# A change to a kernel

A Trainium2 kernel in raw Bass. Each change is traced through the code before it is run; then its result is given, and at the end why.

## The inputs

From the reference program:

~~~python
D_MODEL = 1024
BATCH = 1
SEQ = 4096
DEPTH = 1
D_MIX = D_MODEL
D_POOL = D_MIX // 2
D_MLSTM = D_MIX - D_POOL
POOL_WINDOWS = (2, 4, 8, 16)
N_POOL_GROUPS = len(POOL_WINDOWS)
POOL_GROUP_DIM = D_POOL // N_POOL_GROUPS
N_HEADS = 4
HEAD_DIM = D_MLSTM // N_HEADS
CONV_WIDTH = 4
CHUNK = 128
EPS = 1e-6
OFF_U = 0
OFF_ZP = OFF_U + D_POOL
OFF_Q = OFF_ZP + D_POOL
OFF_K = OFF_Q + D_MLSTM
OFF_V = OFF_K + D_MLSTM
OFF_O = OFF_V + D_MLSTM
OFF_ZM = OFF_O + D_MLSTM
OFF_G = OFF_ZM + D_MLSTM
D_IN_PROJ = OFF_G + 2 * N_HEADS
kernel_name = "hymba_pool_mlstm_adaln_block"
_drawn_inputs = setup_inputs
def setup_inputs(seed: int = 0) -> dict:
    key = jax.random.key(seed)
    ks = jax.random.split(key, 16)
    nrm = jax.random.normal
    f32 = jnp.float32
    x = nrm(ks[0], (BATCH, SEQ, D_MODEL), f32)
    c = nrm(ks[1], (BATCH, D_MODEL), f32)
    norm_g = 1.0 + 0.02 * nrm(ks[2], (DEPTH, D_MODEL), f32)
    w_ada = 0.5 * D_MODEL ** -0.5 * nrm(ks[3], (DEPTH, D_MODEL, 3 * D_MODEL), f32)
    b_ada = 0.01 * nrm(ks[4], (DEPTH, 3 * D_MODEL), f32)
    w_in = D_MODEL ** -0.5 * nrm(ks[5], (DEPTH, D_MODEL, D_IN_PROJ), f32)
    b_igate = 0.1 * nrm(ks[6], (DEPTH, N_HEADS), f32)
    b_fgate = jnp.linspace(3.0, 6.0, N_HEADS, dtype=f32)[None, :] + 0.1 * nrm(ks[7], (DEPTH, N_HEADS), f32)
    b_gates = jnp.concatenate([b_igate, b_fgate], axis=-1)
    conv_w = 0.5 * nrm(ks[8], (DEPTH, CONV_WIDTH, 2 * D_MLSTM), f32)
    conv_b = 0.02 * nrm(ks[9], (DEPTH, 2 * D_MLSTM), f32)
    w_pool = POOL_GROUP_DIM ** -0.5 * nrm(ks[10], (DEPTH, N_POOL_GROUPS, POOL_GROUP_DIM, POOL_GROUP_DIM), f32)
    ls_pool = 1.0 + 0.1 * nrm(ks[11], (DEPTH, D_POOL), f32)
    mh_norm_g = 1.0 + 0.02 * nrm(ks[12], (DEPTH, D_MLSTM), f32)
    w_out = D_MIX ** -0.5 * nrm(ks[13], (DEPTH, D_MIX, D_MODEL), f32)
    final_g = 1.0 + 0.02 * nrm(ks[14], (D_MODEL,), f32)
    return {"x": x, "c": c, "norm_g": norm_g, "w_ada": w_ada, "b_ada": b_ada,
            "w_in": w_in, "b_gates": b_gates, "conv_w": conv_w, "conv_b": conv_b,
            "w_pool": w_pool, "ls_pool": ls_pool, "mh_norm_g": mh_norm_g,
            "w_out": w_out, "final_g": final_g}
def setup_inputs(seed=0):
    import zlib
    import numpy as np
    out = dict(_drawn_inputs(seed))
    spreads = {}
    factors = {'norm_g': 8.0,
     'b_ada': 8.0,
     'conv_b': 64.0,
     'ls_pool': 3.945,
     'mh_norm_g': 64.0,
     'final_g': 8.827,
     'conv_w': 3.968}
    for name, (base, spread) in spreads.items():
        noise = np.random.default_rng([zlib.crc32(name.encode()), seed]).standard_normal(out[name].shape)
        drawn = base * np.exp(spread * noise) if base else spread * noise
        out[name] = __import__('jax').numpy.asarray(drawn.astype(out[name].dtype))
    for name, factor in factors.items():
        out[name] = (out[name] * factor).astype(out[name].dtype)
    return out
~~~

## The kernel

This version passes the check below. Parts that the changes do not touch are left out, as marked.

~~~python
from contextlib import ExitStack
import numpy as np
import concourse.bass as bass
from concourse import mybir
F32 = mybir.dt.float32
F32R = mybir.dt.float32r
BF16 = mybir.dt.bfloat16
ALU = mybir.AluOpType
ACT = mybir.ActivationFunctionType
AX = mybir.AxisListType
P = 128
D = 1024
KT = D // P
SEQ = 4096
BLK = 512
NB = SEQ // BLK
NC = BLK // P
NH = 4
# ... lines 19 to 21 left out
OFF_U, OFF_ZP, OFF_Q, OFF_K, OFF_V, OFF_O, OFF_ZM, OFF_G = (512 * i for i in range(8))
# ... lines 23 to 27 left out
V_UNITS = KT
V_HELD = 4
UNITS = V_UNITS + 2 * 24
TILE_UNITS = V_UNITS + 32
# ... lines 32 to 37 left out
SLOT = 1152
WV = 512 + 8
V_LO = SLOT // 2
PREPS = 8
# ... lines 42 to 44 left out
C_NG, C_C, C_BA, C_CW, C_CB, C_LS, C_MG, C_END = 0, 8, 16, 40, 72, 80, 84, 88
K_ID, K_TRI, K_BIG, K_END = 0, 128, 256, 384
K_COR = 15 * NH
TASK = {}
# ... lines 49 to 57 left out
OFFSET = {"q": OFF_Q, "k": OFF_K, "z": OFF_ZM, "o": OFF_O, "u": OFF_U, "zp": OFF_ZP}
# ... lines 59 to 70 left out
    return u[n - 1] if n else None
# ... lines 72 to 79 stand in the diff
          w_out, final_g, consts, out):
    ring_at, _ = nc.bump_sbuf(LOW * SLOT * 4)
    mixp_at, _ = nc.bump_sbuf(2 * NH * BLK * 4)
    wo_at, _ = nc.bump_sbuf(2 * KT * D * 4)
    with ExitStack() as ctx:
# ... lines 85 to 88 left out
        def sem(name):
            return ctx.enter_context(nc.semaphore(name))
        hT_hi, hT_lo = sb("hT_hi", [P, KT, BLK], F32R), sb("hT_lo", [P, KT, BLK], F32R)
        ada_raw = nc.alloc_sbuf_tensor_at("sb_ada_raw", [P, 8, KT, 256], F32, offset=wo_at)
        gate_raw = nc.alloc_sbuf_tensor_at("sb_gate_raw", [P, KT, D], F32, offset=wo_at)
# ... lines 94 to 100 left out
        w_kept = nc.dram_tensor("w_kept", [UNITS, P, SLOT], F32, kind="Internal").ap()
        mixp_hi = nc.alloc_sbuf_tensor_at("sb_mixp_hi", [P, NH, BLK], F32R, offset=mixp_at)
        mixp_lo = nc.alloc_sbuf_tensor_at("sb_mixp_lo", [P, NH, BLK], F32R, offset=mixp_at + NH * BLK * 4)
        mixm_hi, mixm_lo = sb("mixm_hi", [P, 2, NH, P], F32R), sb("mixm_lo", [P, 2, NH, P], F32R)
        qT, kT, oz = sb("qT", [P, NH, BLK]), sb("kT", [P, NH, BLK]), sb("oz", [P, NH, BLK])
# ... lines 106 to 115 left out
        cmem = sb("cmem", [P, NH, P + 1])
# ... lines 117 to 122 stand in the diff
        cst = sb("cst", [P, K_END])
        warm = sb("warm", [P, NH, 15])
        par = sb("par", [P, C_END])
        gain, shift = sb("gain", [P, KT]), sb("shift", [P, KT])
        silu_c = sb("silu_c", [P, KT])
# ... lines 128 to 148 left out
        o_sq, o_var, o_rs = sb("o_sq", [P, 2]), sb("o_var", [P, 2]), sb("o_rs", [P, 2])
        mhalf = sb("mhalf", [P, NH])
        acc = [bank("acc0"), bank("acc1")]
        sco = bank("sco")
# ... lines 153 to 158 stand in the diff
        fold_turned = k_w
        ident, tri, bigm = cst[:, K_ID:K_ID + P], cst[:, K_TRI:K_TRI + P], cst[:, K_BIG:K_BIG + P]
# ... lines 161 to 167 stand in the diff
        wout_scaled, wout_hi_done, wout_lo_done = sem("wout_scaled"), sem("wout_hi_done"), sem("wout_lo_done")
        w_loaded = [sem(f"w_loaded{i}") for i in range(RING)]
        w_hi_done, w_lo_done, w_used = sem("w_hi_done"), sem("w_lo_done"), sem("w_used")
# ... lines 171 to 175 left out
        x_sq_done, x_var_done, x_rs_done, x_scaled = sem("x_sq_done"), sem("x_var_done"), sem("x_rs_done"), sem("x_scaled")
        x_T, h_full, h_hi, h_lo = sem("x_T"), sem("h_full"), sem("h_hi"), sem("h_lo")
# ... lines 178 to 182 left out
        fold_loaded = [sem("fold_loaded0"), sem("fold_loaded1")]
        fold_T, fold_T_copied, fold_mm = sem("fold_T"), sem("fold_T_copied"), sem("fold_mm")
        fold_hi, fold_lo = sem("fold_hi"), sem("fold_lo")
        fold_kept = [sem("fold_kept0"), sem("fold_kept1")]
# ... lines 187 to 191 left out
        v_done, v_copied_act, v_copied_dve = sem("v_done"), sem("v_copied_act"), sem("v_copied_dve")
# ... lines 193 to 199 left out
        stored = [sem("stored0"), sem("stored1")]
        o_sq_done, o_var_done, o_rs_done, o_ready = (
            sem("o_sq_done"), sem("o_var_done"), sem("o_rs_done"), sem("o_ready"))
        dve_step = sem("dve_step")
        block = ctx.enter_context(nc.Block())
        gate_sum = x_in[:, 1, :]
        w_in_v = w_in[0].rearrange("(k p) n -> p k n", p=P)
        w_ada_v = w_ada[0].rearrange("(k p) n -> p k n", p=P)
        def reach(eng, sem, value):
            if not (isinstance(value, int) and value <= 0):
                eng.wait_ge(sem, value)
# ... lines 211 to 232 left out
        def chunk(j):
            return slice(P * j, P * j + P)
# ... lines 235 to 237 left out
        def _(sp):
# ... lines 239 to 245 left out
            def load_raw(m, b=0):
                slot_free(b, m)
                if before(m) in (KEEP_FIRST if b == 0 else KEEP_SECOND):
                    kept_wait(before(m))
                if m < V_UNITS:
                    src, dst = w_in_v[:, m, OFF_V:OFF_V + 512], w_raw[:, slot(m), V_LO:V_LO + 512]
                    sp.dma_start(w_raw[:, slot(m), V_LO + 512:V_LO + WV],
                                 w_in_v[:, m, OFF_G:OFF_G + 8]).then_inc(wg_loaded[m], 16)
                else:
                    name, i = TILES[(m - V_UNITS) // 2]
                    half = (m - V_UNITS) % 2
                    off = OFFSET[name] + P * i
                    src = w_in_v[:, 4 * half:4 * half + 4, off:off + P]
                    dst = w_raw[:, slot(m), 512:1024].rearrange("p (k n) -> p k n", n=P)
                sp.dma_start(dst, src).then_inc(w_loaded[slot(m)], 16)
            def keep_w(m, b=0):
                sp.wait_ge(w_lo_done, split_no(b, m) + 1)
                sp.dma_start(both(w_kept[m], m), both(w_split[:, slot(m), :], m).bitcast(F32)).then_inc(w_kept_done[slot(m)], 16)
            def load_w(b, m):
                slot_free(b, m)
# ... lines 266 to 282 stand in the diff
                    sp.wait_ge(x_T, nb * PREPS + (2 * c - 2))
                elif c >= 2:
                    sp.wait_ge(x_sq_done, c - 1)
# ... lines 286 to 296 stand in the diff
            for at, src in ((C_NG, norm_g[0].rearrange("(t p) -> t p", p=P)), (C_C, c[0].rearrange("(t p) -> t p", p=P)),
                            (C_BA, b_ada[0].rearrange("(t p) -> t p", p=P)),
# ... lines 299 to 302 left out
                sp.dma_start(rows[at:at + src.shape[0], :], src).then_inc(par_loaded, 16)
            def load_ada(g):
                half, pair = g % 2, g // 2
# ... lines 306 to 329 stand in the diff
            sp.dma_start(fg[:, :], final_g.partition_broadcast(P)).then_inc(fg_loaded, 16)
            def one_block(b, last, first=False, second=False):
                wout_units = {V_UNITS + 2 * k + 8: k for k in range(KT)} if first else {}
                if first:
                    keep_w(0)
                    keep_w(1)
                for m in range(V_UNITS if first else LOW, UNITS):
# ... lines 337 to 342 stand in the diff
                            f = U_UNITS.index(m)
                            if before(m) in KEEP_FIRST:
                                kept_wait(before(m))
                            sp.wait_ge(fold_kept[f % 2], 32 * (f // 2 + 1))
# ... lines 347 to 358 stand in the diff
                        if m in KEEP_SECOND:
                            load_raw(m, 1)
                        else:
                            if before(m) in KEEP_SECOND:
# ... lines 363 to 394 left out
                load_res(b, 3)
# ... lines 396 to 404 stand in the diff
        @block.tensor
        def _(pe):
            def split3(dst, st_hi, st_lo, mv_hi, mv_lo, start, stop):
# ... lines 408 to 410 left out
            def prep(nb, p, src=x_in):
                c, half = p // 2, p % 2
# ... lines 413 to 419 left out
                last.then_inc(x_T, 1)
            pe.wait_ge(cst_loaded, 16)
            pe.wait_ge(par_loaded, 16 * 7)
            pe.transpose(acc[0][:, 0:P], hm[:, 0, :], ident).then_inc(par_T, 1)
            def ada(s):
                for g in (2 * s, 2 * s + 1):
                    pe.wait_ge(ada_loaded[g], 16)
                    for t in range(2):
                        dst = acc[1][:, 2 * g + t:2 * g + t + 1]
                        for k in range(ADA_SUMMED, KT):
                            pe.matmul(dst, ada_raw[:, g, k, chunk(t)], silu_c[:, k:k + 1], start=k == ADA_SUMMED, stop=False)
                        if t == 0:
# ... lines 432 to 444 stand in the diff
                pe.wait_ge(v_copied_act, 1)
                for n in range(KT):
                    dst = kv[n // 4][:, chunk(n % 4)]
# ... lines 448 to 452 left out
            def one_block(b, last_block, first=False, second=False):
# ... lines 454 to 477 left out
                def v_part(k, chunks):
                    w_wait(k)
                    left, right = slice(0, 256), slice(256, WV)
                    for j in chunks:
                        st_hi, st_lo = hT_hi[:, k, chunk(j)], hT_lo[:, k, chunk(j)]
                        split3(v_left[j], st_hi, st_lo, wv_hi[:, k, left], wv_lo[:, k, left],
                               k == 0 and j % 2 == 0, k == KT - 1 and j % 2 == 1)
                        last = split3(v_right[j][:, 0:WV - 256], st_hi, st_lo, wv_hi[:, k, right],
                                      wv_lo[:, k, right], k == 0, k == KT - 1)
# ... lines 487 to 502 stand in the diff
                    reach(pe, sco_free, b * S_USES)
# ... lines 504 to 506 left out
                    pe.wait_ge(h_lo, b * PREPS + PREPS)
# ... lines 508 to 519 left out
                def fold_product(f):
                    pe.wait_ge(fold_T_copied, f + 1)
                    if f:
                        pe.wait_ge(fold_lo, f)
                    for i in range(4):
                        last = pe.matmul(num[1][:, chunk(i)], fold_turned[:, i, :], wpool[:, f // 2, :], start=True, stop=True)
# ... lines 526 to 532 stand in the diff
                        pe.wait_ge(lf_ready, b + 1)
# ... lines 534 to 606 left out
                def out_m(i):
                    j, cols = i // 2, slice(512 * (i % 2), 512 * (i % 2) + 512)
                    dst = acc_wait("out", i)
                    if first and i == 0:
                        pe.wait_ge(wout_lo_done, KT)
                    if i % 2 == 0:
                        pe.wait_ge(m_lo, b * NC + (j + 1))
                    for h in range(NH):
                        split3(dst[:, :], mixm_hi[:, j % 2, h, :], mixm_lo[:, j % 2, h, :],
                               wo_hi[:, NH + h, cols], wo_lo[:, NH + h, cols], h == 0, False)
                def out_p(i):
                    j, cols = i // 2, slice(512 * (i % 2), 512 * (i % 2) + 512)
                    dst = acc[TASK["out", i] % 2]
# ... lines 620 to 625 left out
                def prep_next(p):
                    if not last_block:
                        if p == 0:
# ... lines 629 to 637 stand in the diff
                    out_p(i)
                    if i == 1:
                        hm_transposed(3)
                    if i in (2, 4, 6):
# ... lines 642 to 650 stand in the diff
            def split_w(m, b=0):
                if m not in (RAW_NO if b == 0 else KEEP_SECOND):
                    return
                act.wait_ge(w_loaded[slot(m)], 16 * (b * SLOT_LOADS[slot(m)] + RANK[m] + 1))
                if m < V_UNITS:
                    act.wait_ge(wg_loaded[m], 16)
                hi, lo = halves(m)
                act.activation(w_split[:, slot(m), hi], w_raw[:, slot(m), lo], ACT.Copy).then_inc(w_hi_done, 1)
# ... lines 659 to 662 left out
            def prep_hi(nb, p):
                act.wait_ge(h_full, nb * PREPS + (p + 1))
                act.activation(hT_hi[:, 4 * (p % 2):4 * (p % 2) + 4, chunk(p // 2)], full[p % 2][:, :, :],
                               ACT.Copy).then_inc(h_hi, 1)
            act.wait_ge(par_ready, 1)
            act.activation(tanh[:, 0:KT], par[:, C_C:C_C + KT], ACT.Tanh, scale=0.5).then_inc(c_tanh, 1)
            act.wait_ge(silu_c_ready, 1)
            def scale_first(c):
# ... lines 671 to 690 stand in the diff
            def one_block(b, last_block, first=False, second=False):
# ... lines 692 to 705 left out
                        act.wait_ge(acc_free[t % 2], b * (TASKS // 2) + (t // 2 + 1))
# ... lines 707 to 715 stand in the diff
                act.activation(g_e[:, :], g_abs[:, :], ACT.Exp, scale=-1.0).then_inc(g_exp_done, 1)
# ... lines 717 to 725 stand in the diff
                                   bias=mp_col[:, :]).then_inc(inter_row_ready, 1)
# ... lines 727 to 729 left out
                def fold_turn(f):
                    act.wait_ge(fold_T, f + 1)
                    if f:
# ... lines 733 to 738 stand in the diff
                        act.wait_ge(fold_kept[f % 2], 32 * (f // 2))
                    act.activation(mixm_hi[:, f % 2, :, :], num[1][:, :].rearrange("p (k n) -> p k n", n=P),
# ... lines 741 to 746 stand in the diff
                    if name in "qk":
# ... lines 748 to 776 left out
                    if first and 0 <= t - FOLD_TILE - 1 < 2 * NH:
# ... lines 778 to 783 stand in the diff
                        last = act.activation(junk[:, chunk(h)], hm[:, h, :], ACT.Square, accum_out=h_sq[:, h:h + 1])
                    last.then_inc(h_sq_done, 1)
                def y_high(g):
# ... lines 787 to 790 left out
                    act.activation(mixp_hi[:, g, :], silu_zp[:, :], ACT.Copy).then_inc(y_hi, 1)
                def m_high(j):
# ... lines 793 to 798 stand in the diff
                    if j > 0:
# ... lines 800 to 840 left out
                for i in range(8):
# ... lines 842 to 849 left out
# ... lines 850 to 858 stand in the diff
            def low_w(m, b=0):
                if m not in (RAW_NO if b == 0 else KEEP_SECOND):
                    return
                pool.wait_ge(w_hi_done, split_no(b, m) + 1)
                hi, lo = halves(m)
                nc.gpsimd.tensor_tensor(w_split[:, slot(m), lo], w_raw[:, slot(m), lo],
                                        w_split[:, slot(m), hi].bitcast(F32), ALU.subtract).then_inc(w_lo_done, 1)
            def prep_lo(nb, p):
                pool.wait_ge(h_hi, nb * PREPS + (p + 1))
                dst = slice(4 * (p % 2), 4 * (p % 2) + 4), chunk(p // 2)
                nc.gpsimd.tensor_tensor(hT_lo[:, dst[0], dst[1]], full[p % 2][:, :, :], hT_hi[:, dst[0], dst[1]].bitcast(F32),
                                        ALU.subtract).then_inc(h_lo, 1)
            def rsqrt(var_done, value, dst, src, done):
                n = src.shape[1]
                pool.wait_ge(var_done, value)
                nc.gpsimd.tensor_tensor(dst, src, mhalf[:, 0:n], ALU.pow).then_inc(done, 1)
# ... lines 875 to 877 left out
# ... lines 878 to 892 stand in the diff
                if first:
                    for m in range(V_UNITS, 44):
                        low_w(m)
                if second:
                    for m in KEEP_SECOND:
                        low_w(m, 1)
                for j in range(NC):
                    m = 44 + 4 * j
                    if j > 0:
                        h_rsqrt(j - 1)
                    for n in range(m, m + 4):
                        if first and n < UNITS:
                            low_w(n)
                        if n == m + 2 and j >= 2 and not last_block:
                            x_rsqrt(b + 1, j - 2)
                h_rsqrt(3)
                for i in range(8):
                    if i % 2 == 0 and not last_block:
                        prep_lo(b + 1, i)
                        prep_lo(b + 1, i + 1)
                    if i in (1, 3) and not last_block:
                        x_rsqrt(b + 1, 2 + i // 2)
                    if i % 2:
# ... lines 916 to 924 stand in the diff
# ... lines 925 to 928 left out
            def step(ins):
                ins.then_inc(dve_step, 1)
                count[0] += 1
                did(dve_step, base[0] + count[0])
            def did(sem, value):
                latest[0] = (sem, value)
            def in_turn():
                reach(dve, *latest[0])
# ... lines 937 to 988 left out
            def sum_ada(g):
                buf = ada_raw[:, g, :, :]
                in_turn()
                dve.wait_ge(ada_loaded[g], 16)
                step(V.tensor_scalar(buf[:, 0, :], buf[:, 0, :], silu_c[:, 0:1], None, ALU.mult))
                for k in range(1, ADA_SUMMED):
                    in_turn()
                    ins = V.scalar_tensor_tensor(buf[:, 0, :], buf[:, k, :], silu_c[:, k:k + 1], buf[:, 0, :], ALU.mult, ALU.add)
                    if k < ADA_SUMMED - 1:
                        step(ins)
                ins.then_inc(ada_summed, 1)
                did(ada_summed, g + 1)
            def modulation(s):
                two = slice(2 * s, 2 * s + 2)
                in_turn()
                dve.wait_ge(ada_used, 2 * s + 2)
                step(V.tensor_tensor(shift[:, two], acc[1][:, 4 * s:4 * s + 2], par[:, C_BA + 2 * s:C_BA + 2 * s + 2], ALU.add))
# ... lines 1006 to 1045 stand in the diff
                else:
                    ins.then_inc(gate_summed, 1)
                    did(gate_summed, 1)
            def wout_scale(k):
# ... lines 1050 to 1052 left out
                for n in range(2):
                    s = slice(512 * n, 512 * n + 512)
                    last = V.tensor_tensor(wo_raw[:, k, s], wo_raw[:, k, s], kv[n][:, :], ALU.mult)
# ... lines 1056 to 1067 left out
            def one_block(b, last_block, first=False):
# ... lines 1069 to 1072 left out
                def acc_wait(name, i):
# ... lines 1074 to 1080 stand in the diff
                def gates_read():
                    dve.wait_ge(v_done, b + 1)
                    for j in range(NC):
                        last = V.tensor_tensor(g_pre[:, j, :], v_right[j][:, 256:WV - 256], bg[:, :], ALU.add)
# ... lines 1085 to 1144 left out
                def wide_rows():
# ... lines 1146 to 1151 left out
                    for src, wide in ((m_row[0:16, :], m_wide), (inter_row, inter_wide)):
                        for h in range(NH):
                            last = V.scalar_tensor_tensor(wide[LO_ROW:LO_ROW + 16, h, :], src, head_mask[:, h:h + 1],
# ... lines 1155 to 1158 left out
                for t, (name, i) in enumerate(TILES[:16]):
                    in_turn()
                    if name in "qk":
# ... lines 1162 to 1167 left out
                        for n in (2, 1, 0):
                            in_turn()
                            ins = V.scalar_tensor_tensor(acc_cv[:, HALO:], sh[:, HALO - 3 + n:HALO - 3 + n + BLK], tap[n],
# ... lines 1171 to 1173 left out
                            else:
                                ins.then_inc(conv_done, 1)
                                did(conv_done, b * 8 + (t + 1))
# ... lines 1177 to 1182 stand in the diff
                    elif name == "z":
                        src, free = acc_wait(name, i)
                        dve.wait_ge(tanh_ready, b * TANHS + (t + 1))
                        V.scalar_tensor_tensor(oz[:, i, :], tanh[:, :], 1.0, src[:, :], ALU.add, ALU.mult).then_inc(free, 1)
                        did(free, b * (TASKS // 2) + (TASK[name, i] // 2 + 1))
                    else:
                        src, free = acc_wait(name, i)
# ... lines 1190 to 1200 stand in the diff
                        maxima()
# ... lines 1202 to 1221 left out
                def heads(j):
# ... lines 1223 to 1236 left out
                    for q in range(2):
                        last = V.tensor_tensor(hm[:, 2 * q:2 * q + 2, :], pairs[q][:, :, 0:P], rows(rden[:, 2 * q:2 * q + 2]),
# ... lines 1239 to 1358 left out
                def out_var(j):
# ... lines 1360 to 1362 left out
                    V.tensor_scalar(o_var[:, s], o_sq[:, s], 1.0 / D, EPS, ALU.mult, ALU.add).then_inc(o_var_done, 1)
                    did(o_var_done, b * NC + (j + 1))
# ... lines 1365 to 1371 stand in the diff
                step(V.memset(warm[:, :, :], 1.0))
# ... lines 1373 to 1393 left out
                        prep_scale(b + 1, 2 + i // 2)
# ... lines 1395 to 1402 stand in the diff
          "mh_norm_g", "w_out", "final_g")
# ... lines 1404 to 1419 left out
~~~

## The check

Each version is built for the chip and then run in the instruction-level simulator with its race detector on. The run must end, and the outputs must be finite and agree with the reference within bounds. A version can fail by a data race, a semaphore race, a deadlock, NaN or inf, wrong values, a read of memory that it has not written, or a refusal by the build. The simulator fills memory that was never written with NaN and refuses most reads of bytes that still belong to an earlier tile. The race detector takes semaphore waits and drains, with what follows from them, as order. Queue order serves between TensorE's matmuls and transposes, except in the row-tile case below; on another engine it does not order a compute instruction's write after an earlier compute instruction's read, whatever the distance. It also counts as data races, when nothing orders them, two engines on one PSUM bank and 32-partition quadrant, reads included; two matmuls from different row tiles of one tiling mode into one bank and quadrant; and two Pool instructions in which different Q7 cores both read or both write the same 16 partitions, the cores being counted from each operand's start partition. A wait on an engine's compute instruction covers its earlier compute instructions. Most reads of SBUF or PSUM bytes last written under another tensor's name are refused, padding included.

## Change 1, to the kernel above

~~~diff
--- before.py
+++ after.py
@@ -72,8 +72,8 @@
 U_UNITS = [unit0("u", g) + half for g in range(4) for half in range(2)]
 RAW_UNITS = [m for m in range(UNITS) if m not in U_UNITS]
 RAW_NO = {m: n for n, m in enumerate(RAW_UNITS)}
-KEEP_FIRST = [m for m in RAW_UNITS if m not in range(V_UNITS, V_UNITS + 32)]
-KEEP_SECOND = list(range(V_UNITS, V_UNITS + 32))
+KEEP_FIRST = [m for m in RAW_UNITS if m not in range(V_UNITS + 16, V_UNITS + 32)]
+KEEP_SECOND = list(range(V_UNITS + 16, V_UNITS + 32))
 KEEP_ORDER = KEEP_FIRST + KEEP_SECOND
 FOLD_TILE = 7
 def build(nc, x, c, norm_g, w_ada, b_ada, w_in, b_gates, conv_w, conv_b, w_pool, ls_pool, mh_norm_g,
@@ -117,6 +117,7 @@
         x_in = sb("x_in", [P, 2, D])
         x_res = sb("x_res", [P, 2, D])
         full = [dmat, k_w]
+        normed = qT[:, :, :].rearrange("p (a h) n -> p a (h n)", a=2)
         junk = tanh[:, :].bitcast(BF16)
         fg = sb("fg", [P, D])
         wpool = q_in
@@ -153,6 +154,7 @@
         bro = bank("bro")
         num = [bank("num0"), bank("num1")]
         kv = [bank("kv0"), bank("kv1")]
+        turned = [num[0], num[1], num[0], num[1], acc[0], acc[1], acc[0], acc[1]]
         v_left = [kv[j // 2][:, 256 * (j % 2):256 * (j % 2) + 256] for j in range(NC)]
         v_right = [sco, bro, num[0], num[1]]
         fold_raw = [dmat[:, :, :].rearrange("p h t -> p (h t)"), x_in[:, 0, 0:512]]
@@ -161,7 +163,8 @@
         cst_loaded, par_loaded, misc_loaded = sem("cst_loaded"), sem("par_loaded"), sem("misc_loaded")
         rows_zeroed, mhalf_ready = sem("rows_zeroed"), sem("mhalf_ready")
         fg_loaded = sem("fg_loaded")
-        ada_loaded, gate_loaded = [sem(f"ada_loaded{g}") for g in range(8)], sem("gate_loaded")
+        ada_loaded, gate_loaded = [sem(f"ada_loaded{g}") for g in range(8)], [sem(f"gate_loaded{k}") for k in range(KT)]
+        modulated = sem("modulated")
         ada_summed, ada_used = sem("ada_summed"), sem("ada_used")
         gate_step, gate_summed = sem("gate_step"), sem("gate_summed")
         wout_loaded = [sem(f"wout_loaded{k}") for k in range(KT)]
@@ -266,17 +269,9 @@
                 n = m % UNITS
                 sp.dma_start(both(w_split[:, slot(n), :], m).bitcast(F32), both(w_kept[n], m)).then_inc(w_loaded[slot(n)], 16)
             def load_fold(f):
-                if f >= 2:
-                    sp.wait_ge(fold_T, f - 1)
                 off = OFF_U + P * (f // 2)
                 sp.dma_start(fold_raw[f % 2].rearrange("p (k n) -> p k n", n=P),
                              w_in_v[:, 4 * (f % 2):4 * (f % 2) + 4, off:off + P]).then_inc(fold_loaded[f % 2], 16)
-            def keep_fold(f):
-                m = U_UNITS[f]
-                sp.wait_ge(fold_lo, f + 1)
-                for n, t in enumerate((mixm_hi, mixm_lo)):
-                    sp.dma_start(w_kept[m][:, 512 * n:512 * n + 512], t[:, f % 2, :, :].rearrange("p h t -> p (h t)").bitcast(F32)).then_inc(
-                        fold_kept[f % 2], 16)
             def load_x(nb, c, setup=False):
                 dst = x_in
                 if not setup:
@@ -286,11 +281,11 @@
                     dst = x_res
                 sp.dma_start(dst[:, c % 2, :], x[0, bass.ds(nb * BLK + c * P, P), :]).then_inc(x_loaded[c % 2], 16)
             def load_res(b, j):
-                reach(sp, stored[j % 2], 16 * (b * 2 + j // 2))
+                reach(sp, o_ready, b * NC + (j - 1))
                 sp.dma_start(x_res[:, j % 2, :], x[0, bass.ds(b * BLK + j * P, P), :]).then_inc(res_loaded[j % 2], 16)
             def store(b, j):
                 sp.wait_ge(o_ready, b * NC + (j + 1))
-                sp.dma_start(out[0, bass.ds(b * BLK + j * P, P), :], x_res[:, j % 2, :]).then_inc(stored[j % 2], 16)
+                sp.dma_start(out[0, bass.ds(b * BLK + j * P, P), :], normed[:, j % 2, :]).then_inc(stored[j % 2], 16)
             sp.dma_start(cst[:, :], consts[:, 0:K_END]).then_inc(cst_loaded, 16)
             rows = hm[:, 0, :]
             sp.wait_ge(rows_zeroed, 1)
@@ -306,24 +301,33 @@
                 off = D * half + 256 * pair
                 sp.dma_start(ada_raw[:, g, :, :], w_ada_v[:, :, off:off + 256]).then_inc(ada_loaded[g], 16)
             def load_gate(k):
-                sp.wait_ge(ada_used, 4)
-                sp.dma_start(gate_raw[:, k, :], w_ada_v[:, k, 2 * D:3 * D]).then_inc(gate_loaded, 16)
+                sp.wait_ge(ada_used, k // 2 + 1)
+                sp.dma_start(gate_raw[:, k, :], w_ada_v[:, k, 2 * D:3 * D]).then_inc(gate_loaded[k], 16)
             def load_wout(k):
                 sp.wait_ge(ada_used, 8)
                 sp.dma_start(wo_raw[:, k, :], w_out[0, P * k:P * k + P, :]).then_inc(wout_loaded[k], 16)
             load_x(0, 0, True)
             load_x(0, 1, True)
             load_ada(0)
+            load_ada(1)
             load_x(0, 2, True)
             load_x(0, 3, True)
-            load_ada(1)
+            load_ada(2)
             load_raw(0)
             load_raw(1)
-            for g in (2, 4, 6):
-                load_ada(g)
-                load_ada(g + 1)
-                load_raw(g)
-                load_raw(g + 1)
+            load_ada(3)
+            load_raw(2)
+            load_raw(3)
+            load_ada(4)
+            load_ada(5)
+            load_raw(4)
+            load_raw(5)
+            load_ada(6)
+            load_ada(7)
+            load_raw(6)
+            load_raw(7)
+            for k in range(KT):
+                load_gate(k)
             sp.dma_start(bg[:, :], b_gates[0].partition_broadcast(P)).then_inc(misc_loaded, 16)
             sp.dma_start(wpool[:, :, :], w_pool[0].rearrange("g c d -> c g d")).then_inc(misc_loaded, 16)
             sp.dma_start(warm[:, :, :].rearrange("p g n -> p (g n)"), consts[:, K_END:K_END + K_COR]).then_inc(misc_loaded, 16)
@@ -337,6 +341,8 @@
                     if first:
                         if m - 4 in KEEP_FIRST and m >= TILE_UNITS:
                             keep_w(m - 4)
+                        if m - 5 in KEEP_FIRST and V_UNITS + 5 <= m < TILE_UNITS:
+                            keep_w(m - 5)
                         if m in RAW_NO:
                             load_raw(m)
                         else:
@@ -347,12 +353,8 @@
                             load_w(b, m)
                         if m - 6 in range(V_UNITS):
                             keep_w(m - 6)
-                        if m - V_UNITS in range(KT):
-                            load_gate(m - V_UNITS)
-                        if m - 26 in range(2 * KT) and m % 2 == 0:
-                            load_fold((m - 26) // 2)
-                        if m - 33 in range(2 * KT) and m % 2 == 1:
-                            keep_fold((m - 33) // 2)
+                        if m in (14, 16):
+                            load_fold((m - 14) // 2)
                     elif second:
                         if m - 5 in KEEP_SECOND:
                             keep_w(m - 5, 1)
@@ -396,9 +398,8 @@
                 store(b, 2)
                 store(b, 3)
             one_block(0, False, True)
-            one_block(1, False, second=True)
-            with sp.Fori(2, NB - 1) as b:
-                one_block(b, False)
+            for b in range(1, NB - 1):
+                one_block(b, False, second=b == 1)
             one_block(NB - 1, True)
             for i in range(2):
                 sp.wait_ge(stored[i], 16 * 2 * NB)
@@ -432,13 +433,16 @@
                             pe.wait_ge(ada_summed, g + 1)
                         last = pe.matmul(dst, ada_raw[:, g, 0, chunk(t)], ones[:, :], start=False, stop=True)
                     last.then_inc(ada_used, 1)
-            def turn_first(k):
-                if k:
-                    pe.wait_ge(h_full, k)
-                for c in range(NC):
-                    if k == 0:
-                        pe.wait_ge(x_scaled, c + 1)
-                    last = pe.transpose(acc[0][:, chunk(c)], (x_in, x_res)[c // 2][:, c % 2, chunk(k)], ident)
+            def turn_first(i):
+                if i < NC:
+                    pe.wait_ge(x_scaled, i + 1)
+                if i in (2, 3, 6, 7):
+                    pe.wait_ge(h_full, i - 1)
+                if i == 5:
+                    pe.wait_ge(modulated, 4)
+                c, half = i % NC, i // NC
+                for n in range(4):
+                    last = pe.transpose(turned[i][:, chunk(n)], (x_in, x_res)[c // 2][:, c % 2, chunk(4 * half + n)], ident)
                 last.then_inc(x_T, 1)
             def gate_broadcast():
                 pe.wait_ge(gate_summed, 1)
@@ -487,16 +491,31 @@
                     return last
                 if first:
                     turn_first(0)
+                    turn_first(1)
                     ada(0)
-                    turn_first(1)
-                    for k in range(V_UNITS):
-                        pe.wait_ge(h_lo, k + 1)
-                        last = v_part(k, range(NC))
-                        last.then_inc(w_used if k < KT - 1 else v_done, 1)
-                        if k in (0, 2, 4):
-                            ada(k // 2 + 1)
-                        if k + 2 < KT:
-                            turn_first(k + 2)
+                    ada(1)
+                    for i in (2, 3, 4):
+                        turn_first(i)
+                    pe.wait_ge(h_lo, 2)
+                    for k in range(4):
+                        v_part(k, (0, 1))
+                    ada(2)
+                    pe.wait_ge(h_lo, 4)
+                    for k in range(4):
+                        v_part(k, (2, 3)).then_inc(w_used, 1)
+                        if k == 1:
+                            ada(3)
+                        if k == 2:
+                            turn_first(5)
+                    turn_first(6)
+                    pe.wait_ge(h_lo, 6)
+                    for k in range(4, KT):
+                        v_part(k, (0, 1))
+                        if k == 4:
+                            turn_first(7)
+                    pe.wait_ge(h_lo, 8)
+                    for k in range(4, KT):
+                        v_part(k, (2, 3)).then_inc(w_used if k < KT - 1 else v_done, 1)
                 else:
                     pe.wait_ge(h_lo, b * PREPS + PREPS // 2)
                     reach(pe, c_done, b * NC)
@@ -526,7 +545,7 @@
                     last.then_inc(fold_mm, 1)
                 for t, (name, i) in enumerate(TILES[:16]):
                     tile(name, i)
-                    if t == 5 and first:
+                    if t == 3 and first:
                         gate_broadcast()
                     if t == 0:
                         bro_wait(1)
@@ -629,9 +648,9 @@
                             pe.wait_ge(h_ready, b * NC + NC)
                         prep(b + 1, p)
                 out_m(0)
+                out_m(1)
                 prep_next(0)
                 prep_next(1)
-                out_m(1)
                 for i in range(8):
                     if i > 1:
                         out_m(i)
@@ -642,9 +661,8 @@
                         prep_next(i)
                         prep_next(i + 1)
             one_block(0, False, True)
-            one_block(1, False, second=True)
-            with pe.Fori(2, NB - 1) as b:
-                one_block(b, False)
+            for b in range(1, NB - 1):
+                one_block(b, False, second=b == 1)
             one_block(NB - 1, True)
         @block.scalar
         def _(act):
@@ -671,20 +689,22 @@
                 act.wait_ge(x_rs_done, c + 1)
                 src = (x_in, x_res)[c // 2][:, c % 2, :]
                 act.activation(src, src, ACT.Copy, scale=x_rs[:, c % 2:c % 2 + 1]).then_inc(x_scaled, 1)
-            def hi_first(k):
-                act.wait_ge(h_full, k + 1)
-                act.activation(hT_hi[:, k, :], full[k % 2][:, :, :].rearrange("p h t -> p (h t)"), ACT.Copy).then_inc(h_hi, 1)
+            def hi_first(i):
+                c, half = i % NC, i // NC
+                act.wait_ge(h_full, i + 1)
+                act.activation(hT_hi[:, 4 * half:4 * half + 4, chunk(c)], full[i % 2][:, :, :], ACT.Copy).then_inc(h_hi, 1)
             for half in range(2):
                 for c in (2 * half, 2 * half + 1):
                     reach(act, x_sq_done, c)
                     prep_sq(0, c, (x_in, x_res)[half])
                 for c in (2 * half, 2 * half + 1):
                     scale_first(c)
-            for k in range(0, KT, 2):
-                split_w(k)
-                split_w(k + 1)
-                hi_first(k)
-                hi_first(k + 1)
+            for m in range(4):
+                split_w(m)
+            for i in range(PREPS):
+                if i in (2, 3, 4, 5):
+                    split_w(i + 2)
+                hi_first(i)
             def wout_high(k):
                 act.wait_ge(wout_scaled, k + 1)
                 act.activation(wo_hi[:, k, :], wo_raw[:, k, :], ACT.Copy).then_inc(wout_hi_done, 1)
@@ -707,9 +727,9 @@
                 def v_copy(n):
                     return act.activation(v[:, 2 * n:2 * n + 2, 0:2, 0:P],
                                           kv[n][:, :].rearrange("p (j h d) -> p j h d", h=2, d=P), ACT.Copy)
-                if first or second:
-                    split_w(8, b)
-                    split_w(9, b)
+                if first:
+                    split_w(8)
+                    split_w(9)
                 act.wait_ge(v_done, b + 1)
                 v_copy(0)
                 act.wait_ge(g_abs_done, b + 1)
@@ -717,9 +737,9 @@
                 act.wait_ge(g_exp_done, b + 1)
                 act.activation(g_e[:, :], g_e[:, :], ACT.Ln, bias=1.0).then_inc(g_ln_done, 1)
                 v_copy(1).then_inc(v_copied_act, 1)
-                if first or second:
-                    split_w(10, b)
-                    split_w(11, b)
+                if first:
+                    split_w(10)
+                    split_w(11)
                 def inter_exponents():
                     act.wait_ge(m_ready, b + 1)
                     act.activation(inter_row, m_row[0:16, :], ACT.Exp, scale=-1.0,
@@ -733,6 +753,16 @@
                         act.wait_ge(fold_mm, f)
                     act.activation(fold_turned[:, :, :], num[0][:, :].rearrange("p (k n) -> p k n", n=P),
                                    ACT.Copy).then_inc(fold_T_copied, 1)
+                def load_fold(f):
+                    off = OFF_U + P * (f // 2)
+                    act.dma_start(fold_raw[f % 2].rearrange("p (k n) -> p k n", n=P),
+                                  w_in_v[:, 4 * (f % 2):4 * (f % 2) + 4, off:off + P]).then_inc(fold_loaded[f % 2], 16)
+                def keep_fold(f):
+                    act.wait_ge(fold_lo, f + 1)
+                    for n, half in enumerate((mixm_hi, mixm_lo)):
+                        act.dma_start(w_kept[U_UNITS[f]][:, 512 * n:512 * n + 512],
+                                      half[:, f % 2, :, :].rearrange("p h t -> p (h t)").bitcast(F32)).then_inc(
+                            fold_kept[f % 2], 16)
                 def fold_high(f):
                     act.wait_ge(fold_mm, f + 1)
                     if f >= 2:
@@ -741,6 +771,8 @@
                                    ACT.Copy).then_inc(fold_hi, 1)
                 for t, (name, i) in enumerate(TILES[:16]):
                     m = V_UNITS + 2 * t + 4
+                    if first and 0 <= t - FOLD_TILE - 2 < 2 * NH:
+                        keep_fold(t - FOLD_TILE - 2)
                     if first or second:
                         split_w(m, b)
                     src, free = acc_wait(name, i)
@@ -778,6 +810,10 @@
                         fold_high(t - FOLD_TILE - 1)
                     if first and 0 <= t - FOLD_TILE < 2 * NH:
                         fold_turn(t - FOLD_TILE)
+                        if t - FOLD_TILE + 2 < 2 * NH:
+                            load_fold(t - FOLD_TILE + 2)
+                if first:
+                    keep_fold(2 * NH - 1)
                 def squares(j):
                     act.wait_ge(h_ready, b * NC + (j + 1))
                     for h in range(NH):
@@ -793,6 +829,8 @@
                     act.wait_ge(sco_free, b * S_USES + (SCO["hm", j] + 1))
                     if j >= 2:
                         act.wait_ge(acc_full, b * TASKS + (TASK["out", 2 * j - 3] + 1))
+                    elif first:
+                        act.wait_ge(fold_kept[j], 32 * NH)
                     act.activation(mixm_hi[:, j % 2, :, :], oz[:, :, chunk(j)], ACT.Copy).then_inc(m_hi, 1)
                 for j in range(NC):
                     m = unit0("u", j) + 4
@@ -850,9 +888,8 @@
                     if i in (1, 3):
                         m_high(2 + i // 2)
             one_block(0, False, True)
-            one_block(1, False, second=True)
-            with act.Fori(2, NB - 1) as b:
-                one_block(b, False)
+            for b in range(1, NB - 1):
+                one_block(b, False, second=b == 1)
             one_block(NB - 1, True)
         @block.gpsimd
         def _(pool):
@@ -878,15 +915,18 @@
             pool.wait_ge(mhalf_ready, 1)
             for c in range(NC):
                 x_rsqrt(0, c)
-            def lo_first(k):
-                pool.wait_ge(h_hi, k + 1)
-                nc.gpsimd.tensor_tensor(hT_lo[:, k, :], full[k % 2][:, :, :].rearrange("p h t -> p (h t)"),
-                                        hT_hi[:, k, :].bitcast(F32), ALU.subtract).then_inc(h_lo, 1)
-            for k in range(0, KT, 2):
-                low_w(k)
-                low_w(k + 1)
-                lo_first(k)
-                lo_first(k + 1)
+            def lo_first(i):
+                c, half = i % NC, i // NC
+                pool.wait_ge(h_hi, i + 1)
+                dst = slice(4 * half, 4 * half + 4), chunk(c)
+                nc.gpsimd.tensor_tensor(hT_lo[:, dst[0], dst[1]], full[i % 2][:, :, :], hT_hi[:, dst[0], dst[1]].bitcast(F32),
+                                        ALU.subtract).then_inc(h_lo, 1)
+            for m in range(4):
+                low_w(m)
+            for i in range(PREPS):
+                if i in (2, 3, 4, 5):
+                    low_w(i + 2)
+                lo_first(i)
             def one_block(b, last_block, first=False, second=False):
                 def h_rsqrt(j):
                     rsqrt(h_var_done, b * NC + (j + 1), h_rs[:, :], h_var[:, :], h_rs_done)
@@ -916,9 +956,8 @@
                         j = i // 2
                         rsqrt(o_var_done, b * NC + (j + 1), o_rs[:, j % 2:j % 2 + 1], o_var[:, j % 2:j % 2 + 1], o_rs_done)
             one_block(0, False, True)
-            one_block(1, False, second=True)
-            with pool.Fori(2, NB - 1) as b:
-                one_block(b, False)
+            for b in range(1, NB - 1):
+                one_block(b, False, second=b == 1)
             one_block(NB - 1, True)
         @block.vector
         def _(dve):
@@ -1006,40 +1045,50 @@
                 step(V.tensor_tensor(gain[:, two], acc[1][:, 4 * s + 2:4 * s + 4],
                                      par[:, C_BA + KT + 2 * s:C_BA + KT + 2 * s + 2], ALU.add))
                 in_turn()
-                step(V.scalar_tensor_tensor(gain[:, two], gain[:, two], 1.0, par[:, C_NG + 2 * s:C_NG + 2 * s + 2],
-                                            ALU.add, ALU.mult))
-            def full_first(k):
+                V.scalar_tensor_tensor(gain[:, two], gain[:, two], 1.0, par[:, C_NG + 2 * s:C_NG + 2 * s + 2],
+                                       ALU.add, ALU.mult).then_inc(modulated, 1)
+                did(modulated, s + 1)
+            def full_first(i):
+                c, half = i % NC, i // NC
                 in_turn()
-                dve.wait_ge(x_T, k + 1)
-                if k >= 2:
-                    dve.wait_ge(h_lo, k - 1)
-                V.tensor_scalar(full[k % 2][:, :, :].rearrange("p h t -> p (h t)"), acc[0][:, :], gain[:, k:k + 1],
-                                shift[:, k:k + 1], ALU.mult, ALU.add).then_inc(h_full, 1)
-                did(h_full, k + 1)
+                dve.wait_ge(x_T, i + 1)
+                if i >= 2:
+                    dve.wait_ge(h_lo, i - 1)
+                for n in range(4):
+                    k = 4 * half + n
+                    last = V.tensor_scalar(full[i % 2][:, n, :], turned[i][:, chunk(n)], gain[:, k:k + 1], shift[:, k:k + 1],
+                                           ALU.mult, ALU.add)
+                last.then_inc(h_full, 1)
+                did(h_full, i + 1)
             prep_var(0, 0)
             prep_var(0, 1)
             sum_ada(0)
+            sum_ada(1)
             prep_var(0, 2)
             prep_var(0, 3)
-            sum_ada(1)
-            for s in range(4):
-                if s:
-                    sum_ada(2 * s)
-                    sum_ada(2 * s + 1)
-                modulation(s)
-                full_first(2 * s)
-                full_first(2 * s + 1)
+            sum_ada(2)
+            modulation(0)
+            sum_ada(3)
+            modulation(1)
+            full_first(0)
+            full_first(1)
+            sum_ada(4)
+            full_first(2)
+            sum_ada(5)
+            full_first(3)
+            sum_ada(6)
+            modulation(2)
+            sum_ada(7)
+            modulation(3)
+            for i in range(4, PREPS):
+                full_first(i)
             def sum_gate(k):
+                in_turn()
+                dve.wait_ge(gate_loaded[k], 16)
                 if k == 0:
-                    dve.wait_ge(gate_loaded, 16 * KT)
-                in_turn()
-                for n in range(2):
-                    s = slice(512 * n, 512 * n + 512)
-                    if k == 0:
-                        ins = V.tensor_scalar(gate_sum[:, s], gate_raw[:, k, s], silu_c[:, k:k + 1], None, ALU.mult)
-                    else:
-                        ins = V.scalar_tensor_tensor(gate_sum[:, s], gate_raw[:, k, s], silu_c[:, k:k + 1], gate_sum[:, s],
-                                                     ALU.mult, ALU.add)
+                    ins = V.tensor_scalar(gate_sum, gate_raw[:, k, :], silu_c[:, k:k + 1], None, ALU.mult)
+                else:
+                    ins = V.scalar_tensor_tensor(gate_sum, gate_raw[:, k, :], silu_c[:, k:k + 1], gate_sum, ALU.mult, ALU.add)
                 if k < KT - 1:
                     ins.then_inc(gate_step, 1)
                     did(gate_step, k + 1)
@@ -1074,7 +1123,10 @@
                     t = TASK[name, i]
                     dve.wait_ge(acc_full, b * TASKS + (t + 1))
                     return acc[t % 2], acc_free[t % 2]
-                if not first:
+                if first:
+                    for k in range(6):
+                        sum_gate(k)
+                else:
                     did(o_ready, b * NC)
                 in_turn()
                 g_i, g_f = g_pre[:, :, 0:NH], g_pre[:, :, NH:2 * NH]
@@ -1177,6 +1229,9 @@
                         V.tensor_copy(halo_qk[:, t, :], sh[:, HALO + BLK - 3:HALO + BLK]).then_inc(shifted_free, 1)
                         dve.wait_ge(tanh_ready, b * TANHS + (t + 1))
                         dve.wait_ge(conv_done, b * 8 + (t + 1))
+                        if t == 0:
+                            for i2 in range(2):
+                                reach(dve, stored[i2], 16 * 2 * b)
                         V.scalar_tensor_tensor((qT if name == "q" else kT)[:, i, :], tanh[:, :], 1.0, acc_cv[:, HALO:],
                                                ALU.add, ALU.mult).then_inc(qk_ready, 1)
                         did(qk_ready, b * 8 + (t + 1))
@@ -1190,11 +1245,10 @@
                         dve.wait_ge(tanh_ready, b * TANHS + (t + 1))
                         V.tensor_tensor(oz[:, i, :], tanh[:, :], oz[:, i, :], ALU.mult).then_inc(free, 1)
                         did(free, b * (TASKS // 2) + (TASK[name, i] // 2 + 1))
-                    if first and 1 <= t <= 4:
-                        sum_gate(2 * t - 2)
-                        sum_gate(2 * t - 1)
                     if t == 0:
                         log_gates()
+                    if first and t < 2:
+                        sum_gate(6 + t)
                     if t == 2:
                         running_max()
                     if t == 4:
@@ -1365,7 +1419,8 @@
                 def out_norm(j):
                     in_turn()
                     dve.wait_ge(o_rs_done, b * NC + (j + 1))
-                    V.scalar_tensor_tensor(x_res[:, j % 2, :], x_res[:, j % 2, :], o_rs[:, j % 2:j % 2 + 1], fg[:, :],
+                    reach(dve, stored[j % 2], 16 * (b * 2 + j // 2))
+                    V.scalar_tensor_tensor(normed[:, j % 2, :], x_res[:, j % 2, :], o_rs[:, j % 2:j % 2 + 1], fg[:, :],
                                            ALU.mult, ALU.mult).then_inc(o_ready, 1)
                     did(o_ready, b * NC + (j + 1))
                 in_turn()
@@ -1395,8 +1450,7 @@
                 out_norm(3)
                 assert count[0] == DVE_STEPS, count[0]
             one_block(0, False, True)
-            one_block(1, False)
-            with dve.Fori(2, NB - 1) as b:
+            for b in range(1, NB - 1):
                 one_block(b, False)
             one_block(NB - 1, True)
 INPUTS = ("x", "c", "norm_g", "w_ada", "b_ada", "w_in", "b_gates", "conv_w", "conv_b", "w_pool", "ls_pool",
~~~

### Trace

1. The hunks, in order:
- Keep lists: units 8..23 move from KEEP_SECOND to KEEP_FIRST.
- `normed` is a new [P, 2, 1024] view of qT.
- `turned` names the banks num0, num1, num0, num1, acc0, acc1, acc0, acc1.
- `gate_loaded` becomes eight semaphores; `modulated` is new.
- SP: `load_fold` loses a wait, `keep_fold` moves to ACT, `load_res` waits on o_ready, and stores read `normed`. Setup loads are reordered, gate loads move earlier, keeps at m-5 are added, and fold loads sit at m = 14 and 16. The dynamic loops become Python loops on every engine.
- PE: `turn_first` works by chunk and half. Both `ada(0)` and `ada(1)` precede any projection, and v_part is halved. gate_broadcast moves to t == 3, and out_m(1) moves before prep_next(0).
- ACT and Pool: hi_first/lo_first go by chunk and half, splits are reordered, fold DMAs are added, and m_high waits on fold_kept.
- DVE: `modulation` increments `modulated`, the setup order is new, sum_gate is one wide instruction, stored waits are added, and out_norm writes `normed`.

2. `normed` and the stores. qT holds 4*512 = 2048 fp32 per partition, so [P, 2, 1024] fits. `out_norm(j)` waits `stored[j % 2], 16 * (b * 2 + j // 2)`. At b=1, j=2 that is 48: two stores of block 0 and one of block 1 on that parity. The next block's q/k writes wait for 32*b on both parities at t == 0, which is every earlier store, and later tiles follow on DVE. At most one store per parity is in flight, since the next waits for an o_ready that DVE gives only after the stored wait. This half closes.

3. `load_res(b, j)` waits o_ready b*4+j-1. At b=1, j=0 that is 3, meaning out_norm(2) of block 0, the last reader of x_res[:, 0]. At j=3 it is b*4+2, out_norm(1). The stores no longer read x_res, so these counts cover its reuse.

4. Fold and gate. `load_gate(k)` waits `ada_used, k // 2 + 1`. gate_raw[:, k] is 4 KiB at 4k KiB, and each ada_raw group is 8*256*4 = 8 KiB at 8g KiB. Gate rows 0 and 1 lie on group 0, rows 6 and 7 on group 3; each wait covers exactly the group beneath. Each row has its own semaphore. sum_gate starts after full_first(7), whose x_T wait of 8 covers the PE reads of x_in[:, 1] where gate_sum lies. load_fold(0) writes dmat, which is full[0], at m = 14; its order after lo_first(6) depends on slot_free and the ring size, which are left out.

5. New transpose banks. turn_first(0..3) alternate num0 and num1. Trip 2 waits `h_full` 1, so full_first(0) has finished reading num0; trip 3 waits 2 for num1. Trip 4 is acc0, whose last content was the par transpose; x_scaled comes from ACT after its `par_ready` wait. Trip 5 is acc1, where the ada columns live, and it waits `modulated, 4`, so all modulation reads are over. Trips 6 and 7 wait h_full 5 and 6, matching acc0 and acc1. v_part(2, 3) writes v_right in num0 and num1 only after h_lo 4, which follows full_first(3). These are ordered.

6. Does anything hold `ada(s + 1)` away from acc[1] while `modulation(s)` reads it? The ada destination is `acc[1][:, 2 * g + t:2 * g + t + 1]`, with all 128 output partitions, so every group uses one bank and all four quadrants. modulation(s) waits `ada_used, 2 * s + 2` and reads acc[1][:, 4s:4s+2] and then 4s+2:4s+4.

7. The old order first. PE ran ada(0), then v_part(0) behind `pe.wait_ge(h_lo, 1)`, then ada(1). h_lo 1 comes from Pool after ACT's h_hi 1, after h_full 1, which DVE's full_first(0) gives after modulation(0). That chain kept the PE write behind the DVE reads. For ada(2), after v_part(2), h_lo 3 does the same through full_first(2) and modulation(1).

8. The new order: PE issues `ada(0)` and `ada(1)` back to back. Inside ada(1), g = 2: `pe.wait_ge(ada_loaded[2], 16)`, t = 0 matmuls for k from ADA_SUMMED to 7 into column 4, then `pe.wait_ge(ada_summed, 3)`, the final matmul, then t = 1 into column 5. Then g = 3: ada_loaded[3], matmuls into column 6, and only there `ada_summed, 4`.

9. DVE meanwhile runs sum_ada(0), sum_ada(1), prep_var(0, 2), prep_var(0, 3), sum_ada(2), modulation(0), sum_ada(3). When sum_ada(2) brings ada_summed to 3, both sides are released: PE does the last g = 2 matmul for t = 0, the t = 1 matmuls and the early g = 3 matmuls, while DVE passes ada_used 2 and reads acc[1][:, 0:2] and [:, 2:4]. Could ada_used 2 or ada_summed 3 order them? ada_used 2 orders only groups 0 and 1 before the read. ada_summed 3 precedes the read rather than following it. The first wait that follows modulation(0) is ada_summed 4, after the conflicting writes. On PE, `modulated` is waited on only by turn_first(5).

10. Different columns do not help. The Trainium skill's PSUM page states that a TensorE write and a VectorE read in one bank and quadrant collide whatever the address, and the check counts that as a data race. modulation(2) against ada(3) has the same form: sum_ada(6) releases g = 6 while DVE goes on to modulation(2).

11. Deadlock check for that stretch. ada(1) needs sum_ada(3), which follows modulation(0), which needs only ada_used 2. ada(2) is reached after h_lo 2, given by full_first(1). Sum 4 and sum 5 need only loads, and full_first(2), (3) need transposes already issued before ada(2). ada(3) comes after h_lo 4; sum 6, modulation(2) and sum 7 then run in turn. No cycle appears before the conflict.

12. Forecast: the unordered pair in step 9 is missing an edge on every schedule, in setup, before any output exists. The unseen fold ordering is only a possibility and is of the same class. A data race on the acc1 PSUM bank is expected first.

Verdict before the run: it fails with a data race (chance of passing: 5 in 100).

### Result

The version failed with a data race.

~~~text
PsumBankConflict: PSUM bank conflict (core 0): DVE READ(ps_acc1) and the earlier PE WRITE(ps_acc1) both use PSUM bank 1, partitions 0-31, and nothing orders them: the earlier instruction is PE instruction #33 and engine DVE is only synchronized with PE instructions through #25.
Prior Instruction I-1399 :  PE Matmult out=[dt.float32@ps_acc1_set+5:[[512, 128], [1, 1]]] in=[dt.float32@sb_ones_set:[[1, 128], [1, 1]], dt.float32@sb_ada_raw_49_set+4224:[[16384, 128], [1, 128]]] start_tensor_calc=False stop_tensor_calc=True tile_size=(128, 128) tile_position=(0, 0)  update:S[ada_used]++1
Current Instruction I-14102 : DVE TensorTensor wait:S[ada_used]>=2 out=[dt.float32@sb_shift_set:[[8, 128], [1, 2]]] in=[dt.float32@ps_acc1_set:[[512, 128], [1, 2]], dt.float32@sb_par_set+16:[[88, 128], [1, 2]]] op=AluOpType.add  update:S[dve_step]++1
~~~

## Trying a fix

Steps 6 to 9 found this fault: the DVE read waiting `S[ada_used]>=2` is modulation(0)'s shift add, and PE #33, writing `ps_acc1_set+5`, is ada(1)'s group 2, t = 1. DVE knows PE only through #25. A repair can hold each later ada(s) behind modulation(s - 1); one wait inside `ada` also covers ada(2) and ada(3).

~~~diff
--- before.py
+++ after.py
@@ -424,4 +424,6 @@
             pe.transpose(acc[0][:, 0:P], hm[:, 0, :], ident).then_inc(par_T, 1)
             def ada(s):
+                if s:
+                    pe.wait_ge(modulated, s)
                 for g in (2 * s, 2 * s + 1):
                     pe.wait_ge(ada_loaded[g], 16)
~~~

`modulated` s is given after the last acc1 read of modulation(s - 1), so no ada write can meet it. No cycle appears: modulation(0) needs sums 0 to 2 and ada(0); modulation(1) precedes the h_lo 2 that ada(2) already awaits; modulation(2) needs ada(2) and sum 6, both before ada(3). The remaining risk is a hidden second fault, chiefly where the moved fold DMAs or the keep lists meet left-out lines. Chance of passing: 64 in 100.

The patched version passed the check.

The pass confirms that the acc1 conflict is gone; the patched version was not run on a chip. The patch cures the fault: one wait in `ada` holds `ada(1)` to `ada(3)` behind the preceding modulation's reads. It gives up the overlap in which the first `ada(1)` matmuls run while DVE is still in `sum_ada(2)`. The moved fold DMAs and the new keep lists were run only together with the rest.

## Why change 1 failed

A conflict goes by bank and quadrant, not by column: the check's rules say so, and so does the Trainium skill's PSUM page. In the kernel before the change, `pe.wait_ge(h_lo, k + 1)` ahead of `ada(k // 2 + 1)` held PE behind the DVE reads. On a chip, not run, an overlap raises `PSUM_COLLISION` and mostly gives the reader wrong data, per the skill.

The trace in hindsight. Steps 8 to 10 decided it, and they hold. The second conflict that step 10 names, `modulation(2)` against `ada(3)`, was not reported in the failing version; in the patched version the same wait orders it.

Step 4 left the order of `load_fold(0)` after `lo_first(6)` open. Printed lines point to an order: SP runs `keep_w(8)` at m = 13 and waits there on `w_lo_done`, and Pool issues `low_w(8)` after `lo_first(7)`. The count in that wait likely covers `low_w(8)`; it rests on `split_no`, which is left out. The patched version keeps that code and the check does not object to it. The store and residual counts of steps 2 and 3 also stand in the patched version.

To carry over. When TensorE work is moved and its output shares a PSUM bank and 32-partition quadrant with ScalarE or VectorE accesses, check for each such access both the count that covers all earlier matmuls there and the wait that holds the next one back; distinct columns do not separate them.
